# A change to a kernel

A Trainium2 kernel in Tile for eight cores. Each change is traced through the code before it is run; then its result is given, and at the end why.

## The inputs

From the reference program:

~~~python
D_MODEL = 1024
BATCH = 1
SEQ = 512
DEPTH = 1
GRID_W = 64
CTX_LEN = 256
HEAD_DIM = 64
N_HEADS = 16
N_KV_HEADS = 4
GROUP = N_HEADS // N_KV_HEADS
ATTN_W = N_HEADS * HEAD_DIM
KV_W = N_KV_HEADS * HEAD_DIM
WINDOW = 128
ATTN_BLOCK = 128
ATTN_SCALE = HEAD_DIM ** -0.5
ROPE_BASE = 10000.0
ROPE_PAIRS = HEAD_DIM // 4
POOL_WINDOWS = (2, 4, 8, 16)
N_POOL_GROUPS = len(POOL_WINDOWS)
POOL_W = D_MODEL
POOL_GROUP_W = POOL_W // N_POOL_GROUPS
IN_W = ATTN_W + 2 * KV_W + POOL_W + 2 * D_MODEL
SPLIT_POINTS = (ATTN_W, ATTN_W + KV_W, ATTN_W + 2 * KV_W,
                ATTN_W + 2 * KV_W + POOL_W, ATTN_W + 2 * KV_W + POOL_W + D_MODEL)
N_EXPERTS = 32
TOP_K = 4
D_FF = D_MODEL
SWIGLU_ALPHA = 1.702
SWIGLU_LIMIT = 7.0
EXPERT_BLOCK = 128
NORM_EPS = 1e-5
NEG_INF = -1e30
kernel_name = 'hybrid_dit_gqa_pool_moe_block'
_drawn_inputs = setup_float32
def setup_float32(seed: int = 0) -> dict:
    key = jax.random.key(0)
    ks = jax.random.split(key, 24)
    def nrm(k, shape, scale):
        return jax.random.normal(k, shape, jnp.float32) * scale
    D = D_MODEL
    return {
        'x': nrm(ks[0], (BATCH, SEQ, D), 1.0),
        'c': nrm(ks[1], (BATCH, D), 1.0),
        'ctx': nrm(ks[2], (BATCH, CTX_LEN, D), 1.0),
        'c_ctx': nrm(ks[3], (D,), 1.0),
        'w_ada': nrm(ks[4], (DEPTH, D, 6 * D), 0.5 * D ** -0.5),
        'b_ada': nrm(ks[5], (DEPTH, 6 * D), 0.02),
        'norm1_g': 1.0 + nrm(ks[6], (DEPTH, D), 0.02),
        'norm2_g': 1.0 + nrm(ks[7], (DEPTH, D), 0.02),
        'w_in': nrm(ks[8], (DEPTH, D, IN_W), D ** -0.5),
        'b_in': nrm(ks[9], (DEPTH, IN_W), 0.02),
        'attn_sink': nrm(ks[10], (DEPTH, N_HEADS), 0.5),
        'w_pool': nrm(ks[11], (DEPTH, N_POOL_GROUPS, POOL_GROUP_W, POOL_GROUP_W), POOL_GROUP_W ** -0.5),
        'pool_scale': 1.0 + nrm(ks[12], (DEPTH, POOL_W), 0.02),
        'w_attn_br': nrm(ks[13], (DEPTH, ATTN_W, D), ATTN_W ** -0.5),
        'w_pool_br': nrm(ks[14], (DEPTH, POOL_W, D), POOL_W ** -0.5),
        'w_out': nrm(ks[15], (DEPTH, D, D), D ** -0.5),
        'w_router': nrm(ks[16], (DEPTH, D, N_EXPERTS), D ** -0.5),
        'b_router': nrm(ks[17], (DEPTH, N_EXPERTS), 0.01),
        'w_gu': nrm(ks[18], (DEPTH, N_EXPERTS, D, 2 * D_FF), D ** -0.5),
        'b_gu': nrm(ks[19], (DEPTH, N_EXPERTS, 2 * D_FF), 0.02),
        'w_down': nrm(ks[20], (DEPTH, N_EXPERTS, D_FF, D), D_FF ** -0.5),
        'b_down': nrm(ks[21], (DEPTH, N_EXPERTS, D), 0.02),
        'final_g': 1.0 + nrm(ks[22], (D,), 0.02),
    }
def setup_float32(seed=0):
    import zlib
    import numpy as np
    out = dict(_drawn_inputs(seed))
    spreads = {}
    factors = {'ctx': 3.335,
     'norm1_g': 8.0,
     'norm2_g': 19.682,
     'b_in': 6.552,
     'attn_sink': 8.0,
     'pool_scale': 7.963,
     'b_router': 48.84,
     'b_gu': 42.091,
     'b_down': 64.0,
     'final_g': 8.326}
    for name, (base, spread) in spreads.items():
        noise = np.random.default_rng([zlib.crc32(name.encode()), seed]).standard_normal(out[name].shape)
        drawn = base * np.exp(spread * noise) if base else spread * noise
        out[name] = __import__('jax').numpy.asarray(drawn.astype(out[name].dtype))
    for name, factor in factors.items():
        out[name] = (out[name] * factor).astype(out[name].dtype)
    return out
def setup_inputs():
    return {k: jnp.asarray(v).astype(jnp.bfloat16) for k, v in setup_float32(0).items()}
~~~

## The kernel

This version passes the check below. Parts that the changes do not touch are left out, as marked.

~~~python
import numpy as np
import ml_dtypes
import concourse.bass as bass
import concourse.tile as tile
from concourse import mybir
bf = mybir.dt.bfloat16
f32 = mybir.dt.float32
AF = mybir.ActivationFunctionType
ALU = mybir.AluOpType
AX = mybir.AxisListType
CORES8 = ("core_a", "core_b", "hbm")
D = 1024
SEQ = 512
C = 96
NE = 4
SCALE = 64.0 ** -0.5
EPS = 1e-5
WINDOW_NS = 1400
def input_shard_spec():
    return {
        "w_attn_br": (None, None, CORES8),
        "w_pool_br": (None, None, CORES8),
# ... lines 23 to 25 left out
        "attn_sink": (None, CORES8),
        "w_gu": (None, CORES8, None, None),
        "b_gu": (None, CORES8, None),
        "w_down": (None, CORES8, None, None),
        "b_down": (None, CORES8, None),
    }
def _consts():
    n = 128
    i = np.arange(n)
    ident = np.eye(n, dtype=np.float32)
    rot = np.zeros((n, n), np.float32)
    for m in range(n):
        if (m % 32) < 16:
            rot[m + 16, m] = -1.0
        else:
            rot[m - 16, m] = 1.0
    t = np.arange(SEQ)
    row = (t // 64).astype(np.float32)
    col = (t % 64).astype(np.float32)
    inv = 10000.0 ** (-np.arange(16, dtype=np.float32) / 16)
    ang = np.zeros((64, SEQ), np.float32)
    for d in range(64):
        ang[d] = (row if d < 32 else col) * inv[d % 16]
# ... lines 49 to 53 left out
    ustrict = (i[:, None] < i[None, :]).astype(np.float32)
    ones = np.ones((n, n), np.float32)
    iota = np.tile(np.arange(C, dtype=np.float32)[None, :], (n, 1))
    a = np.concatenate([ident, ones, left, right, ustrict, iota], 1)
    f = np.concatenate([rot, cos, sin], 1).astype(np.float32)
    pool = np.zeros((4, n, 5, n), np.float32)
    for g, w in enumerate((2, 4, 8, 16)):
        h = w // 2
        B = np.zeros((SEQ, SEQ), np.float64)
        for tt in range(SEQ):
            lo, hi = max(tt - h, 0), min(tt + h, SEQ)
            B[tt, lo:hi] = 1.0 / (hi - lo)
            B[tt, tt] -= 1.0
        BT = B.T
        blk = lambda s, d_: BT[s * n:(s + 1) * n, d_ * n:(d_ + 1) * n]
        for j, (s, d_) in enumerate([(1, 1), (0, 0), (3, 3), (0, 1), (2, 1)]):
            pool[g, :, j, :] = blk(s, d_)
    c = lambda v: np.ascontiguousarray(v).astype(ml_dtypes.bfloat16)
    return c(a), np.ascontiguousarray(f), c(pool.reshape(4, n, 5 * n))
def kernel(tc, ins, outs):
    nc = tc.nc
    V, S, G, T = nc.vector, nc.scalar, nc.gpsimd, nc.tensor
# ... lines 76 to 80 left out
    GROUPS = [list(range(8))]
    SYNC = mybir.DependencyInfo(mybir.DependencyClass.Sync, mybir.DependencyReason.DATA)
    with (
        tc.tile_pool(name="per", bufs=1) as per,
        tc.tile_pool(name="ring", bufs=6) as ring,
        tc.tile_pool(name="ps", bufs=4, space=bass.MemoryType.PSUM) as ps,
        tc.tile_pool(name="ps2", bufs=2, space=bass.MemoryType.PSUM) as ps2,
    ):
        def bank(shape, dt=f32):
            return ps.tile(shape, dt, tag="b", name="b")
        def rsqrt(o, v, tmp):
            yi = o.bitcast(mybir.dt.int32)
            V.tensor_scalar(yi, v.bitcast(mybir.dt.int32), 1, None, ALU.arith_shift_right)
            V.tensor_scalar(yi, yi, -1.0, 1597463007.0, ALU.mult, ALU.add)
            for _ in range(2):
                V.scalar_tensor_tensor(tmp, o, -0.5, o, ALU.mult, ALU.mult)
                V.tensor_tensor(tmp, tmp, v, ALU.mult)
                V.scalar_tensor_tensor(o, tmp, 1.5, o, ALU.add, ALU.mult)
        def bank2(shape, dt=f32):
            return ps2.tile(shape, dt, tag="b2", name="b2")
        CA = per.tile([128, 128 * 5 + C], bf, name="CA")
        ident, ones, ML, MR, US = (CA[:, i * 128:(i + 1) * 128] for i in range(5))
        IOTA = CA[:, 640:640 + C]
        am_all = per.tile([128, 16, 512], bf, name="am_all")
        attn_all, merged_all = am_all[:, 0:8, :], am_all[:, 8:16, :]
        pool_all = per.tile([128, 8, 512], bf, name="pool_all")
        out_all = am_all[0:64].rearrange("p (r h) f -> p r (h f)", h=2)
        modA = per.tile([128, 8, 2, 2], f32, name="modA")
        modB = per.tile([128, 8, 4], f32, name="modB")
        st_all = per.tile([128, 8, 132], f32, name="st_all")
        x1_all = per.tile([128, 8, 64], f32, name="x1_all")
        cols = per.tile([128, 73], f32, name="cols")
        bgu = per.tile([128, 64], f32, name="bgu")
        bdn = per.tile([128, 1024], bf, name="bdn")
        x1T = per.tile([128, 512], f32, name="x1T")
        PW = per.tile([C, NE, 512], bf, name="PW")
        xg = per.tile([128, NE, 8, C], bf, name="xg")
        modx = per.tile([128, 4, 8], f32, name="modx")
        wq = []
        def chained_load(out, in_, ns):
            d = nc.sync.dma_start(out=out, in_=in_)
            after = 0
            for prev, pns in reversed(wq):
                if after >= WINDOW_NS:
                    tc.add_manual_dep(d.ins, prev.ins.name, SYNC, reason="stream window")
                    break
                after += pns
            wq.append((d, ns))
            return d
        nch = [0]
        late_pool = [None]
        def chunk(shape):
            i = nch[0]
            nch[0] += 1
            pool = ring if i < 6 or 14 <= i < 20 else late_pool[0]
            return pool.tile(shape, bf, tag="w", name="w")
        def load_expert(e):
            wg = ins["w_gu"][0, e].rearrange("(k p) f -> p k f", p=128)
            wd = ins["w_down"][0, e].rearrange("(k p) f -> p k f", p=128)
            parts = []
            for src, n in ((wg, 0), (wg, 2), (wg, 1), (wg, 3), (wd, 0), (wd, 1)):
                w = chunk([128, 8, 512])
                for z in range(4):
                    chained_load(w[:, 2 * z:2 * z + 2, :], src[:, 2 * z:2 * z + 2, n * 512:(n + 1) * 512], 795)
                parts.append(w)
            return parts
        cc_cm = tc.collective(
            replica_groups=GROUPS,
# ... lines 149 to 151 left out
        with cc_cm as cc:
            sm = cc.sems
            with tc.tile_pool(name="b2p", bufs=1) as b2:
                br_cm = tc.tile_pool(name="brp", bufs=1)
                br = br_cm.__enter__()
                ar_cm = tc.tile_pool(name="early", bufs=1, side="right")
                er = ar_cm.__enter__()
                cx = er.tile([128, 2, 8], bf, name="cx")
                nc.sync.dma_start(out=cx[:, 0, :], in_=ins["c"][0].rearrange("(p k) -> p k", k=8))
                nc.scalar.dma_start(out=cx[:, 1, :], in_=ins["c_ctx"][:].rearrange("(p k) -> p k", k=8))
                wadA = er.tile([128, 8, 256], bf, name="wadA", tag="wadA")
                wada = ins["w_ada"][0].rearrange("(p k) c -> p k c", k=8)
                chained_load(wadA[:], wada[:, :, bass.ds(pid * 256, 256)], 1556)
                rowA = er.tile([56, 128], bf, name="rowA")
                nc.scalar.dma_start(out=rowA[0:8, :], in_=ins["norm1_g"][0].rearrange("(a b) -> a b", b=128))
                nc.scalar.dma_start(out=rowA[8:56, :], in_=ins["b_ada"][0].rearrange("(a b) -> a b", b=128))
                nc.scalar.dma_start(out=CA[:], in_=ca_d[:, :])
                CF = er.tile([128, 1152], f32, name="CF")
                ROT, COS, SIN = CF[:, 0:128], CF[:, 128:640], CF[:, 640:1152]
                xin = er.tile([128, 6, 1024], bf, name="xin", tag="x12")
                rows = er.tile([17, 128], bf, name="rows")
                brow = er.tile([33, 576], bf, name="brow")
                G.memset(brow[:], 0.0)
                brr = er.tile([1, 34], bf, name="brr")
                shr = er.tile([128, 8, 33], bf, name="shr")
                G.memset(shr[:], 0.0)
                G.memset(bdn[:], 0.0)
                V1 = er.tile([128, 6, 65], bf, name="V1")
                V.memset(V1[:, :, 64:65], 1.0)
                KT = er.tile([65, 768], bf, name="KT")
                V.memset(KT[64:65, :], 1.0)
                stdr = er.tile([33, 768], bf, name="stdr")
                V.memset(stdr[:], 0.0)
                onef = br.tile([128, 1], bf, name="onef")
                V.memset(onef[:], 1.0)
                kcol = (pid // 2) * 64 + 1024
                vcol = (pid // 2) * 64 + 1280
                bin_ = ins["b_in"]
                win = er.tile([128, 8, 832], bf, name="win")
                wi = ins["w_in"][0].rearrange("(k p) c -> p k c", p=128)
                ldx = lambda t: chained_load(xin[:, t, :], ins["x"][0, t * 128:(t + 1) * 128, :] if t < 4 else ins["ctx"][0, (t - 4) * 128:(t - 3) * 128, :], 795)
                tiny = lambda o, i_: nc.sync.dma_start(out=o, in_=i_)
                for t in range(4):
                    ldx(t)
# ... lines 196 to 204 left out
                ldx(4)
                tiny(brr[:, 0:2], ins["attn_sink"][0:1, :])
                ldx(5)
                tiny(brow[0:1, 320:448], bin_[0:1, bass.ds(pid * 128 + 3584, 128)])
                chained_load(win[:, :, 256:320], wi[:, :, bass.ds(vcol, 64)], 728)
                tiny(brow[0:1, 448:576], bin_[0:1, bass.ds(pid * 128 + 2560, 128)])
                chained_load(win[:, :, 320:576], wi[:, :, bass.ds((pid // 2) * 256 + 1536, 256)], 1589)
                tiny(brr[:, 2:34], ins["b_router"][0:1, :])
                chained_load(win[:, :, 576:704], wi[:, :, bass.ds(pid * 128 + 3584, 128)], 1456)
                tiny(rows[0:8, :], ins["norm2_g"][0].rearrange("(a b) -> a b", b=128))
                chained_load(win[:, :, 704:832], wi[:, :, bass.ds(pid * 128 + 2560, 128)], 1456)
                tiny(rows[8:16, :], ins["final_g"][:].rearrange("(a b) -> a b", b=128))
                tiny(rows[16:17, :], ins["pool_scale"][0:1, :])
                poolB = er.tile([128, 5, 128], bf, name="poolB")
                chained_load(poolB[:].rearrange("p a b -> p (a b)"), cp_d[bass.ds(pid // 2, 1), :, :].rearrange("g p f -> (g p) f"), 496)
                wpool = er.tile([128, 2, 128], bf, name="wpool")
                chained_load(wpool[:], ins["w_pool"][0, 0].rearrange("(a p) d -> p a d", p=128), 364)
                wadB = ring.tile([128, 8, 512], bf, tag="w", name="wadB")
                chained_load(wadB[:], wada[:, :, bass.ds(pid * 512 + 2048, 512)], 3144)
                wab = br.tile([128, 8, 128], bf, name="wab")
                wpb = br.tile([128, 8, 128], bf, name="wpb")
                wout = br.tile([128, 8, 128], bf, name="wout")
                wr = br.tile([128, 8, 32], bf, name="wr")
                for t_, nm in ((wpb, "w_pool_br"), (wab, "w_attn_br"), (wout, "w_out")):
                    chained_load(t_[:], ins[nm][0].rearrange("(k p) c -> p k c", p=128), 1456)
                chained_load(wr[:], ins["w_router"][0].rearrange("(k p) e -> p k e", p=128), 448)
                gurow = er.tile([64, 128], bf, name="gurow")
                tiny(gurow[:], ins["b_gu"][0].rearrange("e (j p) -> (e j) p", p=128))
                tiny(bdn[0:4, :], ins["b_down"][0])
                Wt = [load_expert(0)]
                ET = mybir.EngineType
                ms_cm = tc.manual_schedule(engines={ET.PE, ET.Activation, ET.DVE})
                ms_cm.__enter__()
                wz = br.tile([128, 512], bf, name="wz")
                V.memset(wz[:], 0.0)
                def warm(n):
                    p = bank([128, 512])
                    for _ in range(n):
                        T.matmul(p[:], wz[:, 0:128], wz[:], start=True, stop=True)
                warm(8)
                th = er.tile([128, 16], f32, name="th")
                cflat = cx[:].rearrange("p v k -> p (v k)")
                S.activation(th[:], cflat, AF.Tanh, scale=0.5)
                V.tensor_scalar(th[:], th[:], 0.5, 0.5, ALU.mult, ALU.add)
                scf = er.tile([128, 2, 8], f32, name="scf")
                V.tensor_tensor(scf[:].rearrange("p v k -> p (v k)"), th[:], cflat, ALU.mult)
                sc = er.tile([128, 2, 2, 8], bf, name="sc")
                V.tensor_copy(sc[:, 0], scf[:])
                V.tensor_tensor(sc[:, 1], scf[:], sc[:, 0], ALU.subtract)
                pr = bank([128, 56], bf)
                T.transpose(pr[:], rowA[:], ident[0:56, 0:56])
                V.tensor_copy(cols[:, 0:56], pr[:])
                pa = bank([128, 2, 4])
# ... lines 258 to 260 left out
                mA0 = er.tile([128, 2, 2], f32, name="mA0")
                V.tensor_copy(mA0[:], pa[:, :, 0:2])
                mA = er.tile([128, 2, 2], f32, name="mA")
                V.tensor_tensor(mA[:], mA0[:], pa[:, :, 2:4], ALU.add)
                inc = cc.remote_dma_broadcast_einops(modA[:], mA[:], remote_sem=sm[0], repeat="R p a b -> S p R a b")
                ssq = er.tile([128, 6], f32, name="ssq")
                rs1 = er.tile([128, 6], f32, name="rs1")
                rtmp = er.tile([128, 6], f32, name="rtmp")
                std = er.tile([128, 6], bf, name="std")
                rsh = er.tile([128, 2, 6], bf, name="rsh")
                xT = er.tile([128, 8, 768], bf, name="xT")
                jk = er.tile([128, 1024], bf, name="jk", tag="t1")
                rsB = er.tile([128, 768], f32, name="rsB")
                cosr = er.tile([128, 512], f32, name="cosr")
                sinr = er.tile([128, 512], f32, name="sinr")
                gs1 = er.tile([128, 2, 8], f32, name="gs1")
                wc = er.tile([128, 8, 128], bf, name="wc")
                ws = er.tile([128, 8, 320], bf, name="ws", tag="wadA")
                bro = er.tile([33, 576], bf, name="bro")
                def xtrans(t):
                    p = bank([128, 8, 128], bf)
                    for k in range(8):
                        T.transpose(p[:, k, :], xin[:, t, k * 128:(k + 1) * 128], ident)
                    return p
                def xsq(t):
                    S.activation(jk[:], xin[:, t, :], AF.Square, accum_out=ssq[:, t:t + 1])
                def stats_ops(a, b):
                    o, v, tmp = rs1[:, a:b], ssq[:, a:b], rtmp[:, a:b]
                    oi, vi = o.bitcast(mybir.dt.int32), v.bitcast(mybir.dt.int32)
                    ops = [lambda: V.tensor_scalar(v, v, 1.0 / D, EPS, ALU.mult, ALU.add),
                           lambda: V.tensor_scalar(oi, vi, 1, None, ALU.arith_shift_right),
                           lambda: V.tensor_scalar(oi, oi, -1.0, 1597463007.0, ALU.mult, ALU.add)]
                    for _ in range(2):
                        ops += [lambda: V.scalar_tensor_tensor(tmp, o, -0.5, o, ALU.mult, ALU.mult),
                                lambda: V.tensor_tensor(tmp, tmp, v, ALU.mult),
                                lambda: V.scalar_tensor_tensor(o, tmp, 1.5, o, ALU.add, ALU.mult)]
                    ops += [lambda: V.tensor_copy(rsh[:, 0, a:b], o),
                            lambda: V.tensor_tensor(std[:, a:b], v, o, ALU.mult),
                            lambda: V.tensor_tensor(rsh[:, 1, a:b], o, rsh[:, 0, a:b], ALU.subtract)]
                    return ops
                def weave(*lists):
                    lists = [list(l) for l in lists]
                    while any(lists):
                        for l in lists:
                            if l:
                                l.pop(0)()
# ... lines 307 to 336 left out
                V.tensor_copy(b5[:, 4:6, 1, :], b5[:, 6:8, 0, :])
                def scale(lo, hi):
                    return [lambda k=k: V.tensor_scalar(ws[:, k, lo:hi], win[:, k, lo:hi], gs1[:, 0, k:k + 1], None, ALU.mult) for k in range(8)]
                def proj(w, c0, n, lo, hi):
                    p = bank([n, hi - lo])
                    for k in range(8):
                        T.matmul(p[:], w[:, k, c0:c0 + n], xT[:, k, lo:hi], start=(k == 0), stop=False)
                    return p
                def proj_bias(p, b0, n, lo, hi):
                    T.matmul(p[:], bro[:, b0:b0 + n], stdr[:, lo:hi], start=False, stop=True)
                n4 = lambda ap: ap.rearrange("p (n q) -> p n q", n=4)
                Q2 = er.tile([65, 4, 2, 128], bf, name="Q2")
# ... lines 349 to 371 left out
                raw = er.tile([128, 512], f32, tag="raw", name="raw")
                S.copy(raw[:], pq[:])
                t1 = er.tile([128, 512], f32, tag="t1", name="t1")
                t2 = er.tile([128, 512], f32, tag="t2", name="t2")
# ... lines 376 to 390 left out
                t1 = er.tile([128, 512], f32, tag="t1", name="t1")
                t2 = er.tile([128, 512], f32, tag="t2", name="t2")
# ... lines 393 to 404 left out
                nsink = er.tile([128, 2], f32, name="nsink")
                psink = er.tile([128, 2], f32, name="psink")
                brb = br.tile([128, 32], f32, name="brb")
# ... lines 408 to 410 left out
                un = er.tile([128, 4, 256], bf, name="un")
                def vcproj():
                    p = bank([128, 2, 64])
                    for t in (4, 5):
                        for k in range(8):
                            T.matmul(p[:, t - 4, :], xT[:, k, t * 128:(t + 1) * 128], wc[:, k, 64:128], start=(k == 0), stop=False)
                        T.matmul(p[:, t - 4, :], stdr[:, t * 128:(t + 1) * 128], bro[:, 256:320], start=False, stop=True)
                    V.tensor_tensor(V1[:, 4:6, 0:64], p[:], rs1[:, 4:6].unsqueeze(2).to_broadcast([128, 2, 64]), ALU.mult)
                def vuproj(t):
                    p = bank([128, 320])
                    T.matmul(p[:], xT[:, 0, t * 128:(t + 1) * 128], win[:, 0, 256:576], start=True, stop=False)
                    T.matmul(p[:, 0:64], stdr[:, t * 128:(t + 1) * 128], bro[:, 256:320], start=False, stop=False)
                    for k in range(1, 8):
                        T.matmul(p[:], xT[:, k, t * 128:(t + 1) * 128], win[:, k, 256:576], start=False, stop=(k == 7))
                    V.tensor_scalar(V1[:, t, 0:64], p[:, 0:64], rs1[:, t:t + 1], None, ALU.mult)
                    S.activation(un[:, t, :], p[:, 64:320], AF.Copy, scale=rs1[:, t:t + 1])
                attn = er.tile([128, 512], bf, name="attn")
                att = {}
                def band(n):
                    return max(n - 1, 0), min(n + 1, 3) + 1
                def pass1(n):
                    lo, hi = band(n)
                    nl = hi - lo
                    H = nl * 64 + 128
                    mx = er.tile([128, 2], f32, tag="mx", name="mx", bufs=2)
# ... lines 436 to 451 left out
                    nm = er.tile([128, 2], bf, tag="nm", name="nm", bufs=2)
                    V.scalar_tensor_tensor(nm[:], mx[:], -1.0, nsink[:], ALU.mult, ALU.min)
                    att[n] = nm
                def pass1b(n):
                    nm = att[n]
                    pn = bank([65, 2, 128])
                    for a in range(2):
                        T.matmul(pn[:, a, :], nm[:, a:a + 1].to_broadcast([128, 65]), ident, start=True, stop=True)
                    V.tensor_copy(Q2[64:65, n, :, :], pn[64:65])
                    es = er.tile([128, 2], f32, tag="es", name="es", bufs=2)
                    V.tensor_tensor(es[:], nm[:], psink[:], ALU.add)
                    S.activation(es[:], es[:], AF.Exp, scale=SCALE)
                    att[n] = es
                def pass2(n):
                    lo, hi = band(n)
                    kts = [4, 5] + list(range(lo, hi))
                    PT = er.tile([128, 5, 2, 128], bf, tag="PT", name="PT", bufs=2)
# ... lines 469 to 481 left out
                def pv(n):
                    es, PT, kts = att[n]
                    po = bank([128, 2, 65])
                    for a in range(2):
                        for i, kt in enumerate(kts):
                            T.matmul(po[:, a, :], PT[:, i, a, :], V1[:, kt, :], start=(i == 0), stop=(i == len(kts) - 1))
                    V.tensor_tensor(es[:], es[:], po[:, :, 64], ALU.add)
                    V.reciprocal(es[:], es[:])
                    an = er.tile([128, 2, 64], bf, tag="an", name="an", bufs=2)
                    V.tensor_tensor(an[:], po[:, :, 0:64], es[:].unsqueeze(2).to_broadcast([128, 2, 64]), ALU.mult)
                    att[n] = an
                def fin(n):
                    p = bank([128, 128], bf)
                    T.transpose(p[:], att[n][:].rearrange("p a d -> p (a d)"), ident)
                    V.tensor_copy(attn[:, n * 128:(n + 1) * 128], p[:])
                def send_attn(h):
                    return cc.remote_dma_broadcast_einops(attn_all[:, :, h * 256:(h + 1) * 256], attn[:, h * 256:(h + 1) * 256], remote_sem=sm[2 if h == 0 else 9], repeat="R p f -> S p R f")
# ... lines 499 to 532 left out
                pr2 = bank([128, 17], bf)
                T.transpose(pr2[:], rows[:], ident[0:17, 0:17])
                V.tensor_copy(cols[:, 56:73], pr2[:])
                diff = er.tile([128, 2, 512], bf, name="diff")
                for ct in range(2):
                    p = bank([128, 512])
                    for t in range(4):
                        o = p[:, t * 128:(t + 1) * 128]
                        lst = [(t, 1 if t == 0 else 2 if t == 3 else 0)]
                        if t > 0:
                            lst.append((t - 1, 3))
                        if t < 3:
                            lst.append((t + 1, 4))
                        for i, (src, bi) in enumerate(lst):
                            T.matmul(o, un[:, src, ct * 128:(ct + 1) * 128], poolB[:, bi, :], start=(i == 0), stop=(i == len(lst) - 1), skip_group_check=True)
                    S.copy(diff[:, ct, :], p[:])
                pm = bank([128, 512])
                for ct in range(2):
                    T.matmul(pm[:], wpool[:, ct, :], diff[:, ct, :], start=(ct == 0), stop=(ct == 1))
                pl = er.tile([128, 512], bf, name="pl")
# ... lines 553 to 555 left out
                for g, c0 in ((0, 704), (1, 576)):
                    p = proj(win, c0, 128, 0, 512)
                    proj_bias(p, c0 - 256, 128, 0, 512)
                    t_ = br.tile([128, 512], f32, name=f"sg{g}")
                    V.tensor_tensor(t_[:], p[:], rsB[:, 0:512], ALU.mult)
                    S.activation(t_[:], t_[:], AF.Tanh, scale=0.5)
                    sg.append(t_)
                xsT = br.tile([128, 512], bf, name="xsT")
                V.tensor_copy(xsT[:], xT[:, bass.ds(pid, 1), 0:512].rearrange("p a b -> p (a b)"))
# ... lines 565 to 570 left out
                mB = br.tile([128, 4], f32, name="mB")
                mB0 = br.tile([128, 4], f32, name="mB0")
# ... lines 573 to 575 left out
                pg = bank([128, 64], bf)
                T.transpose(pg[:], gurow[:], ident[0:64, 0:64])
                V.tensor_copy(bgu[:], pg[:])
                ar_cm.__exit__(None, None, None)
                late_cm = tc.tile_pool(name="late", bufs=8, side="right", reuse_waits="tile")
                late_pool[0] = late_cm.__enter__()
                Wt.append(load_expert(1))
                def warmb(n):
                    p = bank2([128, 512])
                    for _ in range(n):
                        T.matmul(p[:], wz[:, 0:128], wz[:], start=True, stop=True)
                mg = br.tile([128, 512], bf, name="mg")
                im = []
# ... lines 589 to 597 left out
                for h in range(2):
# ... lines 599 to 603 left out
                    V.tensor_tensor(mg[:, hs], sg[0][:, hs], sg[1][:, hs], ALU.add)
                    im.append(cc.remote_dma_broadcast_einops(merged_all[:, :, hs], mg[:, hs], remote_sem=sm[3 if h == 0 else 10], repeat="R p f -> S p R f"))
                cc.wait_inc(sm[8], ib, acquire=[modB[:]])
                V.tensor_tensor(modx[:].rearrange("p a b -> p (a b)"), modB[:].rearrange("p r j -> p (r j)"), cols[:, 24:56], ALU.add)
                my = br.tile([128, 8], f32, name="my")
                V.tensor_copy(my[:, 0:3], modx[:, 0:3, bass.ds(pid, 1)].rearrange("p a b -> p (a b)"))
                V.tensor_copy(my[:, 3:4], cols[:, 56:64][:, bass.ds(pid, 1)])
                V.tensor_scalar(my[:, 4:5], my[:, 2:3], 1.0, my[:, 3:4], ALU.add, ALU.mult)
                wrs = br.tile([128, 32], bf, name="wrs")
                V.tensor_copy(wrs[:], wr[:, bass.ds(pid, 1), :].rearrange("p a b -> p (a b)"))
                shb = br.tile([128, 8, 128], bf, name="shb")
                V.tensor_copy(shb[:], modx[:, 1, :].unsqueeze(2).to_broadcast([128, 8, 128]))
                pc0 = bank([128, 32])
                for k in range(8):
                    T.matmul(pc0[:], shb[:, k, :], wr[:, k, :], start=(k == 0), stop=(k == 7))
                c0 = br.tile([128, 32], f32, name="c0")
                V.tensor_tensor(c0[:], pc0[:], brb[:], ALU.add)
                warmb(7)
                sq = br.tile([128, 512], bf, name="sq")
                yh = br.tile([128, 2, 512], bf, name="yh")
                py = bank([128, 4, 128], bf)
                yn = br.tile([128, 512], bf, name="yn")
                st = br.tile([128, 2, 66], f32, name="st")
                ist = []
                for h in range(2):
# ... lines 629 to 633 left out
                    V.scalar_tensor_tensor(x1T[:, hs], po_[:], my[:, 0:1], xsT[:, hs], ALU.mult, ALU.add)
                    S.activation(yh[:, 0, hs], x1T[:, hs], AF.Copy, scale=my[:, 4:5])
                    S.activation(sq[:, hs], x1T[:, hs], AF.Square)
                    V.scalar_tensor_tensor(yh[:, 1, hs], x1T[:, hs], my[:, 4:5], yh[:, 0, hs], ALU.mult, ALU.subtract)
                    pst = bank([128, 2, 33])
                    for t in range(2):
                        ts_ = slice(h * 256 + t * 128, h * 256 + t * 128 + 128)
                        T.transpose(py[:, 2 * h + t, :], yh[:, 0, ts_], ident)
                        T.matmul(pst[:, t, 32:33], sq[:, ts_], onef[:], start=True, stop=True, skip_group_check=True)
                        for j in range(2):
                            T.matmul(pst[:, t, 0:32], yh[:, j, ts_], wrs[:], start=(j == 0), stop=(j == 1), skip_group_check=True)
                    V.tensor_copy(st[:, h, :], pst[:].rearrange("p a b -> p (a b)"))
                    ist.append(cc.remote_dma_broadcast_einops(st_all[:, :, h * 66:(h + 1) * 66], st[:, h, :], remote_sem=sm[4 if h == 0 else 11], repeat="R p f -> S p R f"))
                    S.copy(yn[:, hs], py[:, 2 * h:2 * h + 2, :].rearrange("p a b -> p (a b)"))
                    if h == 0:
                        warmb(2)
# ... lines 650 to 652 left out
                tot = br.tile([128, 4, 32], f32, name="tot")
                rs2 = br.tile([128, 4], f32, name="rs2")
                vr2 = br.tile([128, 2, 4], f32, name="vr2")
                sv = st_all[:].rearrange("p r (t f) -> p t f r", t=4)
                for h in range(2):
                    t2_ = slice(2 * h, 2 * h + 2)
                    cc.wait_inc(sm[4 if h == 0 else 11], ist[h], acquire=[st_all[:, :, h * 66:(h + 1) * 66]])
                    V.tensor_reduce(vr2[:, 0, t2_], sv[:, t2_, 32, :], AX.X, ALU.add)
                    if h == 0:
                        V.tensor_reduce(tot[:, t2_, :], sv[:, t2_, 0:32, :], AX.X, ALU.add)
                V.tensor_scalar(vr2[:, 0], vr2[:, 0], 1.0 / D, EPS, ALU.mult, ALU.add)
                V.tensor_reduce(tot[:, 2:4, :], sv[:, 2:4, 0:32, :], AX.X, ALU.add)
                rsqrt(rs2[:], vr2[:, 0], vr2[:, 1])
                L = br.tile([128, 4, 32], f32, name="L")
                for t in range(4):
                    V.scalar_tensor_tensor(L[:, t, :], tot[:, t, :], rs2[:, t:t + 1], c0[:], ALU.mult, ALU.add)
                Lm = b2.tile([128, 4, 4], f32, name="Lm")
                V.tensor_copy(Lm[:], L[:, :, bass.ds(pid * 4, 4)])
                m8 = b2.tile([128, 4, 8], f32, name="m8")
                for t in range(4):
                    V.max(m8[:, t, :], L[:, t, :])
                mk = b2.tile([128, 4, 4], bf, name="mk")
                V.tensor_tensor(mk[:], Lm[:], m8[:, :, 3:4].to_broadcast([128, 4, 4]), ALU.is_ge)
                rk = b2.tile([128, 4, 4], f32, name="rk")
                V.tensor_tensor(rk[:], mk[:], rs2[:].unsqueeze(2).to_broadcast([128, 4, 4]), ALU.mult)
                ppos = bank([128, 4, 4])
                for t in range(4):
                    for t0 in range(t):
                        T.matmul(ppos[:, t, :], ones, mk[:, t0, :], start=(t0 == 0), stop=False, skip_group_check=True)
                    T.matmul(ppos[:, t, :], US, mk[:, t, :], start=(t == 0), stop=True, skip_group_check=True)
                pos = b2.tile([128, 4, 4], f32, name="pos")
                V.tensor_copy(pos[:], ppos[:])
                warmb(2)
                oh = b2.tile([128, NE, 4, C], bf, name="oh")
                ow = b2.tile([128, NE, 4, C], bf, name="ow")
                h2 = attn_all.rearrange("p r (t d) -> p r t d", t=4)
                def onehot(e):
                    for t in range(4):
                        V.tensor_scalar(oh[:, e, t, :], IOTA, pos[:, t, e:e + 1], rk[:, t, e:e + 1], ALU.is_equal, ALU.mult)
                def gather(e):
                    for hf in range(2):
                        p = bank([128, 4, C])
                        for k in range(4):
                            for t in range(4):
                                T.matmul(p[:, k, :], h2[:, hf * 4 + k, t, :], oh[:, e, t, :], start=(t == 0), stop=(t == 3))
                        V.tensor_tensor(xg[:, e, hf * 4:hf * 4 + 4, :], p[:], modx[:, 1, hf * 4:hf * 4 + 4].unsqueeze(2).to_broadcast([128, 4, C]), ALU.add)
                onehot(0)
                onehot(1)
                cc.wait_inc(sm[5], iyn, acquire=[attn_all])
                gather(0)
                gather(1)
                ms_cm.__exit__(None, None, None)
                e4 = b2.tile([128, 4, 4], f32, name="e4")
                V.tensor_tensor(e4[:], m8[:, :, 0:4], m8[:, :, 0:1].to_broadcast([128, 4, 4]), ALU.subtract)
                S.activation(e4[:], e4[:], AF.Exp)
                den = b2.tile([128, 4], f32, name="den")
                V.tensor_reduce(den[:], e4[:], AX.X, ALU.add)
                V.reciprocal(den[:], den[:])
                ge = b2.tile([128, 4, 4], f32, name="ge")
                V.tensor_tensor(ge[:], Lm[:], m8[:, :, 0:1].to_broadcast([128, 4, 4]), ALU.subtract)
                S.activation(ge[:], ge[:], AF.Exp)
                V.tensor_tensor(ge[:], ge[:], mk[:], ALU.mult)
                V.tensor_tensor(ge[:], ge[:], den[:].unsqueeze(2).to_broadcast([128, 4, 4]), ALU.mult)
                def pw(e):
                    for t in range(4):
                        G.tensor_scalar(ow[:, e, t, :], IOTA, pos[:, t, e:e + 1], ge[:, t, e:e + 1], ALU.is_equal, ALU.mult)
                    p = bank([C, 512], bf)
                    for t in range(4):
                        T.transpose(p[:, t * 128:(t + 1) * 128], ow[:, e, t, :], ident)
                    S.copy(PW[:, e, :], p[:])
                br_cm.__exit__(None, None, None)
                with tc.tile_pool(name="work", bufs=2, reuse_waits="tile") as work:
                    y = work.tile([C, NE, 1024], bf, name="y", tag="y", bufs=1)
                    for e in range(2, NE):
                        Wt.append(load_expert(e))
                    sel = work.tile([128, NE, C], bf, tag="sel", name="sel", bufs=1)
                    V.tensor_scalar(sel[:], ident[:, 0:NE].unsqueeze(2).to_broadcast([128, NE, C]), 2.0, None, ALU.mult)
                    yc = work.tile([128, 8, 512], bf, tag="yc", name="yc", bufs=1)
                    def up(e):
                        wt = Wt[e]
                        act = work.tile([128, 8, C], bf, tag="act", name="act")
                        xe = xg[:, e]
                        for hf in range(2):
                            pgl = []
                            for part in range(2):
                                p = bank([128, 4, C])
                                w = wt[2 * hf + part]
                                for j in range(4):
                                    for k in range(8):
                                        T.matmul(p[:, j, :], w[:, k, j * 128:(j + 1) * 128], xe[:, k, :], start=(k == 0), stop=(k == 7))
                                pgl.append(p)
                            bg = bgu[:, e * 16 + hf * 4: e * 16 + hf * 4 + 4].unsqueeze(2).to_broadcast([128, 4, C])
                            bl = bgu[:, e * 16 + 8 + hf * 4: e * 16 + 8 + hf * 4 + 4].unsqueeze(2).to_broadcast([128, 4, C])
                            g_ = work.tile([128, 4, C], bf, tag="g_", name="g_")
                            l_ = work.tile([128, 4, C], bf, tag="l_", name="l_")
                            t_ = work.tile([128, 4, C], bf, tag="t_", name="t_")
                            V.tensor_tensor(g_[:], pgl[0][:], bg, ALU.add)
                            V.tensor_scalar(g_[:], g_[:], 7.0, None, ALU.min)
                            S.activation(t_[:], g_[:], AF.Tanh, scale=0.851)
                            V.tensor_tensor(l_[:], pgl[1][:], bl, ALU.add)
                            V.tensor_scalar(l_[:], l_[:], 7.0, -7.0, ALU.min, ALU.max)
                            V.scalar_tensor_tensor(t_[:], t_[:], 1.0, g_[:], ALU.add, ALU.mult)
                            V.scalar_tensor_tensor(act[:, hf * 4:hf * 4 + 4, :], l_[:], 1.0, t_[:], ALU.add, ALU.mult)
                        return act
                    def down(e, act):
                        py2 = bank2([C, 2, 512])
                        for h in range(2):
                            T.matmul(py2[:, h, :], sel[:, e, :], bdn[:, h * 512:(h + 1) * 512], start=True, stop=False)
                            for f in range(8):
                                T.matmul(py2[:, h, :], act[:, f, :], Wt[e][4 + h][:, f, :], start=False, stop=(f == 7))
                            S.activation(y[:, e, h * 512:(h + 1) * 512], py2[:, h, :], AF.Copy, scale=0.5)
                    ms2 = tc.manual_schedule(engines={ET.PE})
                    ms2.__enter__()
                    a0 = up(0)
                    onehot(2)
                    gather(2)
                    down(0, a0)
                    a1 = up(1)
                    onehot(3)
                    gather(3)
                    down(1, a1)
                    a2 = up(2)
                    for e in range(NE):
                        pw(e)
                    down(2, a2)
                    a3 = up(3)
                    for k in range(8):
                        p = bank([128, 512])
                        for e2 in range(3):
                            T.matmul(p[:], y[:, e2, k * 128:(k + 1) * 128], PW[:, e2, :], start=(e2 == 0), stop=(e2 == 2))
                        S.activation(yc[:, k, :], p[:], AF.Copy, scale=modx[:, 3, k:k + 1])
                    down(3, a3)
                    ms2.__exit__(None, None, None)
                    iy = 0
                    pav = pool_all[:].rearrange("p r (k t) -> p r k t", k=8)
                    for k in range(8):
                        p = bank([128, 512])
                        T.matmul(p[:], y[:, 3, k * 128:(k + 1) * 128], PW[:, 3, :], start=True, stop=True)
                        V.scalar_tensor_tensor(yc[:, k, :], p[:], modx[:, 3, k:k + 1], yc[:, k, :], ALU.mult, ALU.add)
                        if k % 4 == 3:
                            ks = slice(k - 3, k + 1)
                            iy += cc.remote_dma_broadcast_einops(pav[:, :, ks, :], yc[:, ks, :], remote_sem=sm[6], rearrange="R p k (S t) -> S p R k t")
                    cc.wait_inc(sm[6], ix + iy, acquire=[x1_all[:], pool_all[:]])
                    pf = bank([128, 512])
                    for r in range(8):
                        T.matmul(pf[:], ident, pool_all[:, r, :], start=(r == 0), stop=(r == 7))
                    x2 = work.tile([128, 8, 64], f32, tag="x2", name="x2", bufs=1)
                    V.tensor_tensor(x2[:], pf[:].rearrange("p (k t) -> p k t", k=8), x1_all[:], ALU.add)
                    sq2 = work.tile([128, 8, 64], bf, tag="sq2", name="sq2", bufs=1)
                    S.activation(sq2[:], x2[:], AF.Square)
                    pss = bank([128, 64])
                    for k in range(8):
                        T.matmul(pss[:], ones, sq2[:, k, :], start=(k == 0), stop=(k == 7))
                    r3 = work.tile([128, 64], f32, tag="r3", name="r3", bufs=1)
                    vr3 = work.tile([128, 2, 64], f32, tag="vr3", name="vr3", bufs=1)
                    V.tensor_scalar(vr3[:, 0], pss[:], 1.0 / D, EPS, ALU.mult, ALU.add)
                    rsqrt(r3[:], vr3[:, 0], vr3[:, 1])
                    xf = work.tile([128, 8, 64], f32, tag="xf", name="xf", bufs=1)
                    V.tensor_tensor(xf[:], x2[:], cols[:, 64:72].unsqueeze(2).to_broadcast([128, 8, 64]), ALU.mult)
                    xo = work.tile([128, 8, 64], bf, tag="xo", name="xo", bufs=1)
                    V.tensor_tensor(xo[:], xf[:], r3[:].unsqueeze(1).to_broadcast([128, 8, 64]), ALU.mult)
                    pz = bank([64, 1024], bf)
                    for k in range(8):
                        T.transpose(pz[:, k * 128:(k + 1) * 128], xo[:, k, :], ident)
                    zo = work.tile([64, 1024], bf, tag="zo", name="zo", bufs=1)
                    S.copy(zo[:, 0:512], pz[:, 0:512])
                    V.tensor_copy(zo[:, 512:1024], pz[:, 512:1024])
                    inc = cc.remote_dma_broadcast_einops(out_all, zo[:], remote_sem=sm[7], repeat="R p f -> S p R f")
                    cc.wait_inc(sm[7], inc, acquire=[out_all])
                late_cm.__exit__(None, None, None)
        nc.sync.dma_start(out=outs[0][0].rearrange("(r p) f -> p r f", p=64), in_=out_all)
~~~

## The check

Each version is built for the chip and then run in the instruction-level simulator with its race detector on. The run must end, and the outputs must be finite and agree with the reference within bounds. A version can fail by a data race, a semaphore race, a deadlock, NaN or inf, wrong values, a read of memory that it has not written, or a refusal by the build. The simulator fills memory that was never written with NaN and refuses most reads of bytes that still belong to an earlier tile. Tile gives a tile its slot at its first write; tiles of one tag take their slots in the order in which the code first writes them, while other ready work may be reordered; a deadlock over slots is found when the kernel is built. The race detector takes semaphore waits and drains, with what follows from them, as order. Queue order serves between TensorE's matmuls and transposes, except in the row-tile case below; on another engine it does not order a compute instruction's write after an earlier compute instruction's read, whatever the distance. It also counts as data races, when nothing orders them, two engines on one PSUM bank and 32-partition quadrant, reads included; two matmuls from different row tiles of one tiling mode into one bank and quadrant; and two Pool instructions in which different Q7 cores both read or both write the same 16 partitions, the cores being counted from each operand's start partition. A wait on an engine's compute instruction covers its earlier compute instructions. Most reads of SBUF or PSUM bytes last written under another tensor's name are refused, padding included.

## Change 1, to the kernel above

~~~diff
--- before.py
+++ after.py
@@ -121,7 +121,7 @@
             d = nc.sync.dma_start(out=out, in_=in_)
             after = 0
             for prev, pns in reversed(wq):
-                if after >= WINDOW_NS:
+                if after >= (WINDOW_NS):
                     tc.add_manual_dep(d.ins, prev.ins.name, SYNC, reason="stream window")
                     break
                 after += pns
@@ -690,14 +690,25 @@
                     for t in range(4):
                         V.tensor_scalar(oh[:, e, t, :], IOTA, pos[:, t, e:e + 1], rk[:, t, e:e + 1], ALU.is_equal, ALU.mult)
                 def gather(e):
+                    gather_to(xg[:, e], oh[:, e])
+                def gather_to(dst, o_):
                     for hf in range(2):
                         p = bank([128, 4, C])
                         for k in range(4):
                             for t in range(4):
-                                T.matmul(p[:, k, :], h2[:, hf * 4 + k, t, :], oh[:, e, t, :], start=(t == 0), stop=(t == 3))
-                        V.tensor_tensor(xg[:, e, hf * 4:hf * 4 + 4, :], p[:], modx[:, 1, hf * 4:hf * 4 + 4].unsqueeze(2).to_broadcast([128, 4, C]), ALU.add)
+                                T.matmul(p[:, k, :], h2[:, hf * 4 + k, t, :], o_[:, t, :], start=(t == 0), stop=(t == 3))
+                        V.tensor_tensor(dst[:, hf * 4:hf * 4 + 4, :], p[:], modx[:, 1, hf * 4:hf * 4 + 4].unsqueeze(2).to_broadcast([128, 4, C]), ALU.add)
                 onehot(0)
                 onehot(1)
+                pcnt = bank([128, 4])
+                for t in range(4):
+                    T.matmul(pcnt[:], ones, mk[:, t, :], start=(t == 0), stop=(t == 3))
+                cmax = b2.tile([128, 1], f32, name="cmax")
+                V.tensor_reduce(cmax[:], pcnt[:], AX.X, ALU.max)
+                cint = b2.tile([128, 1], mybir.dt.int32, name="cint")
+                V.tensor_copy(cint[:], cmax[:])
+                pj = b2.tile([128, 4, 4], f32, name="pj")
+                V.tensor_copy(pj[:], pos[:])
                 cc.wait_inc(sm[5], iyn, acquire=[attn_all])
                 gather(0)
                 gather(1)
@@ -729,9 +740,9 @@
                     V.tensor_scalar(sel[:], ident[:, 0:NE].unsqueeze(2).to_broadcast([128, NE, C]), 2.0, None, ALU.mult)
                     yc = work.tile([128, 8, 512], bf, tag="yc", name="yc", bufs=1)
                     def up(e):
-                        wt = Wt[e]
+                        return up_with(e, Wt[e], xg[:, e])
+                    def up_with(e, wt, xe):
                         act = work.tile([128, 8, C], bf, tag="act", name="act")
-                        xe = xg[:, e]
                         for hf in range(2):
                             pgl = []
                             for part in range(2):
@@ -754,13 +765,54 @@
                             V.scalar_tensor_tensor(t_[:], t_[:], 1.0, g_[:], ALU.add, ALU.mult)
                             V.scalar_tensor_tensor(act[:, hf * 4:hf * 4 + 4, :], l_[:], 1.0, t_[:], ALU.add, ALU.mult)
                         return act
+                    def overflow():
+                        n_tok = nc.values_load(cint[0:1, 0:1], min_val=0, max_val=SEQ)
+                        with tc.If(n_tok > C):
+                            with tc.For_i(1, (SEQ + C - 1) // C, 1):
+                                V.tensor_scalar(pj[:], pj[:], -float(C), None, ALU.add)
+                                for e in range(NE):
+                                    overflow_expert(e)
+                    def overflow_expert(e):
+                        wg = ins["w_gu"][0, e].rearrange("(k p) f -> p k f", p=128)
+                        wd = ins["w_down"][0, e].rearrange("(k p) f -> p k f", p=128)
+                        scr = ring.tile([128, 8, 512], bf, tag="w", name="w")[:].rearrange("p k f -> p (k f)")
+                        xo_ = scr[:, 0:8 * C].rearrange("p (k c) -> p k c", k=8)
+                        oo = scr[:, 768:768 + 4 * C].rearrange("p (t c) -> p t c", t=4)
+                        wo = scr[:, 1152:1152 + 4 * C].rearrange("p (t c) -> p t c", t=4)
+                        PWo = scr[0:C, 1536:2048]
+                        yo = scr[0:C, 2048:3072]
+                        wt = []
+                        for src, n in ((wg, 0), (wg, 2), (wg, 1), (wg, 3)):
+                            w = ring.tile([128, 8, 512], bf, tag="w", name="w")
+                            nc.sync.dma_start(out=w[:], in_=src[:, :, n * 512:(n + 1) * 512])
+                            wt.append(w)
+                        for t in range(4):
+                            V.tensor_scalar(oo[:, t, :], IOTA, pj[:, t, e:e + 1], rk[:, t, e:e + 1], ALU.is_equal, ALU.mult)
+                            V.tensor_scalar(wo[:, t, :], IOTA, pj[:, t, e:e + 1], ge[:, t, e:e + 1], ALU.is_equal, ALU.mult)
+                        gather_to(xo_, oo)
+                        pt = bank([C, 512], bf)
+                        for t in range(4):
+                            T.transpose(pt[:, t * 128:(t + 1) * 128], wo[:, t, :], ident)
+                        S.copy(PWo, pt[:])
+                        act = up_with(e, wt, xo_)
+                        for n in range(2):
+                            w = ring.tile([128, 8, 512], bf, tag="w", name="w")
+                            nc.sync.dma_start(out=w[:], in_=wd[:, :, n * 512:(n + 1) * 512])
+                            wt.append(w)
+                        down_with(e, act, wt, lambda h: yo[:, h * 512:(h + 1) * 512])
+                        for k in range(8):
+                            p = bank([128, 512])
+                            T.matmul(p[:], yo[:, k * 128:(k + 1) * 128], PWo, start=True, stop=True)
+                            V.scalar_tensor_tensor(yc[:, k, :], p[:], modx[:, 3, k:k + 1], yc[:, k, :], ALU.mult, ALU.add)
                     def down(e, act):
+                        down_with(e, act, Wt[e], lambda h: y[:, e, h * 512:(h + 1) * 512])
+                    def down_with(e, act, wt, dst):
                         py2 = bank2([C, 2, 512])
                         for h in range(2):
                             T.matmul(py2[:, h, :], sel[:, e, :], bdn[:, h * 512:(h + 1) * 512], start=True, stop=False)
                             for f in range(8):
-                                T.matmul(py2[:, h, :], act[:, f, :], Wt[e][4 + h][:, f, :], start=False, stop=(f == 7))
-                            S.activation(y[:, e, h * 512:(h + 1) * 512], py2[:, h, :], AF.Copy, scale=0.5)
+                                T.matmul(py2[:, h, :], act[:, f, :], wt[4 + h][:, f, :], start=False, stop=(f == 7))
+                            S.activation(dst(h), py2[:, h, :], AF.Copy, scale=0.5)
                     ms2 = tc.manual_schedule(engines={ET.PE})
                     ms2.__enter__()
                     a0 = up(0)
@@ -781,6 +833,7 @@
                         for e2 in range(3):
                             T.matmul(p[:], y[:, e2, k * 128:(k + 1) * 128], PW[:, e2, :], start=(e2 == 0), stop=(e2 == 2))
                         S.activation(yc[:, k, :], p[:], AF.Copy, scale=modx[:, 3, k:k + 1])
+                    overflow()
                     down(3, a3)
                     ms2.__exit__(None, None, None)
                     iy = 0
~~~

### Trace

1. Diff, in order.
   - `WINDOW_NS` gains parentheses.
   - `gather` delegates to `gather_to(dst, o_)`: tag "b" banks, `h2`, `modx`.
   - New after `onehot(1)`: bank `pcnt`, and b2 tiles `cmax`, `cint`, `pj`.
   - `up` delegates to `up_with(e, wt, xe)`.
   - New `overflow` and `overflow_expert`: `tc.If`, `tc.For_i`, ring tag "w", `act`, banks b and b2, `yc`.
   - `down` delegates to `down_with`.
   - `overflow()` sits between the partial combine into `yc` and `down(3, a3)`.

2. Parentheses: `after >= (WINDOW_NS)` is the same comparison against 1400. The load chain is unchanged.

3. `gather(e)` passes `xg[:, e]`, shape [128, 8, C], and `oh[:, e]`, shape [128, 4, C]. `dst[:, hf*4:hf*4+4, :]` and `o_[:, t, :]` name the old bytes. For hf=1, k=3, t=3 the read is `h2[:, 7, 3, :]`, as before. `up(0)` likewise hands over `Wt[0]` and `xg[:, 0]`. `down(e, act)` gives `Wt[e]` and a lambda yielding `y[:, e, h*512:(h+1)*512]`. In `down_with` the name `wt` is the parameter, so `wt[4 + h]` is entry 4 or 5. The main path computes the same values.

4. `pcnt` is [128, 4] f32, 16 bytes in one bank. Four matmuls use `ones` [128,128] and `mk[:, t, :]` [128,4], with start at t=0 and stop at t=3. This is one group with nothing else in the bank. The result is each local expert's token count, repeated on all partitions. Could the extra bank block PE's manual order? Its only reader, `V.tensor_reduce(cmax...)`, follows directly and depends only on those matmuls. `ppos` was already copied to `pos`. The bank frees before `cc.wait_inc(sm[5])`, so no cycle forms. The operands are bf16 SBUF inputs for PE and one PSUM input for VectorE, which are legal.

5. `cint` is an int32 copy of an integer no larger than 512, so it is exact. `pj` copies all 64 bytes of `pos`. Both are written on every path before the `If`. `cmax`, `cint` and `pj` add 72 bytes raw per partition, small even after padding. They live in b2, which stays open past `br_cm.__exit__`. The overflow code also needs `rk`, `ge` (b2), `modx`, `bgu`, `bdn`, `CA` (per), and `sel`, `yc` (work). None belongs to the closed br pool. `rs2`, which is in br, is already folded into `rk`.

6. Trip counts: `(512 + 95) // 96 = 6`, so `For_i(1, 6, 1)` runs five times. Trip 1 subtracts 96: position 96 becomes 0 and 191 becomes 95. Trip 3 covers 288..383, and trip 5 covers 480..575. Positions below 96 go negative and never match `IOTA`. Is a token that did not choose the expert picked up? Its `rk` and `ge` carry the factor `mk` = 0, so it contributes zero. The arithmetic is right if the branch is taken. If no count exceeds 96, `n_tok > C` is false and the main result stands unchanged. The expected count is 512·4/32 = 64. The page does not give the largest count, but either branch should give valid values.

7. Ring slots before overflow: wadB plus expert 0 gives seven tiles over six slots. Expert 2 uses chunks 12..17, with 14..17 in ring. Expert 3 uses 18..23, with 18 and 19 in ring. At `overflow()` the ring therefore holds expert 2's last four parts and expert 3's first two. Does `down(3)` still need one? It reads `Wt[3][4]` and `[5]`, chunks 22 and 23, which are in late. Ring chunks 18 and 19 are entries 0 and 1, last read in `up(3)`, and expert 2's were last read in `up(2)` or `down(2)`. All six are free when the `If` starts.

8. One overflow expert makes seven ring tiles. By first write these are four up-weights (DMA), then `scr` (written through `oo`), making five slots. After `up_with`, `wd` part 0 can take the sixth slot. Part 1 needs a released one. Up-weight 0 has had its last read in `up_with`, while `scr` stays live for `yo` and `PWo`. Slots come from a free pool, so live `scr` does not force a wait. The next expert begins with all seven tiles dead or dying on earlier reads. No cycle appears.

9. `act` has bufs=2 and `a3` is live across the whole branch. `a2` ended at `down(2)`, so overflow expert 0 takes that slot. Expert 1 takes it again once `down_with` of expert 0 has read it. `a3`'s slot is never demanded under free-pool assignment. A strict rotation would demand it and deadlock, so this is the sharpest point, but the allocator is described as handing out free slots. `g_`, `l_`, `t_` are dead after each half. `py2` is 4096 bytes, two banks, twice, plus four "b" banks: eight in all, unchanged.

10. Layout of `scr` (4096 elements): `xo_` 0..767, `oo` 768..1151, `wo` 1152..1535, `PWo` 1536..2047, `yo` 2048..3071. There is no overlap. Each part is written in full over its named partitions before it is read: `xo_` by both halves, `PWo` by `S.copy` from `pt`, and `yo` by two activations. The weight order wg 0, 2, 1, 3 matches `wt[2 * hf + part]`. The final matmul contracts 96 partitions, [96,128] against [96,512], one bank. `pt` is [96,512] bf16, 1024 bytes, a transpose of matching dtype.

11. Does a remote write collide with overflow reading `h2`? `attn_all` shares memory with `out_all`, which peers write at the end. A peer sends there only after its `cc.wait_inc(sm[6], ix + iy...)`, which needs this core's `yc` sends. Those sends follow the `yc` updates made after the overflow gathers. The order holds with or without the branch. No collective lies inside the `If`, so cores taking different branches do not unbalance `sm` counts.

12. Loop carry: `pj` and `yc` are read and rewritten on every trip. The back edge is a full drain and all-engine barrier, and Tile supplies the waits inside the body. The main loop's initial write to `yc` precedes the branch, and expert 3 is added after it. All eight k slices are covered.

13. Does `tc.If` fit inside `manual_schedule(engines={ET.PE})` and the open collective? An `If` is scheduled as a discrete unit and PE is already in written order, so the printed lines show no conflict.

14. Weighing: no certain fault was found. The riskiest new access is the second `act` allocation while `a3` is live, together with `scr` in the six-slot ring. It is closed by free-pool slots and by `down_with` being the last reader of each overflow `act`. Builder handling of control flow in the manual region remains a smaller doubt. The forecast is a pass.

Verdict before the run: it passes the check (chance of passing: 75 in 100).

### Result

The version deadlocked.

~~~text
concourse.bass_interp.DeadlockException: Deadlock detected!
Tile act_2286 (needed by I-2213, BassTileConditionalBlock from kernel.py::770) is waiting for a slot of tag 'act' (without tag= or offset=, a tile's tag is its name) of pool 'work' (bufs=2); only 1 of that tag's slots is held (by act_2006), but this control-flow block can't start until as many are free as its body uses.
If the tiles on a line above must be live at the same time, raise bufs= for their tag or give some of them another tag.
Core 0, ins I-3272, InstMatmult from kernel.py::812 deadlocked waiting for instruction I-2213, BassTileConditionalBlock from kernel.py::770 to start in instruction I-3272
Core 0, ins I-3272, InstMatmult from kernel.py::812 deadlocked waiting for instruction I-3227, InstMatmult from kernel.py::812 to start in instruction I-3272
Core 0, ins I-3273, InstMatmult from kernel.py::814 deadlocked waiting for instruction I-3272, InstMatmult from kernel.py::812 to start in instruction I-3273
Core 0, ins I-3273, InstMatmult from kernel.py::814 deadlocked waiting for instruction I-3227, InstMatmult from kernel.py::812 to start in instruction I-3273
Core 0, ins I-3274, InstMatmult from kernel.py::814 deadlocked waiting for instruction I-3273, InstMatmult from kernel.py::814 to start in instruction I-3274
Core 0, ins I-3275, InstMatmult from kernel.py::814 deadlocked waiting for instruction I-3274, InstMatmult from kernel.py::814 to start in instruction I-3275
Core 0, ins I-3276, InstMatmult from kernel.py::814 deadlocked waiting for instruction I-3275, InstMatmult from /op
~~~

## Trying a fix

The message says that the conditional block I-2213 (kernel.py::770) cannot start until tag "act" of pool `work`, bufs=2, has as many free slots as its body uses. The body calls `up_with` for four experts, so `act_2286` and its successors claim both slots. One is held by `act_2006`, which is `a3` from `up(3)`. Its last reads are in `down(3, a3)`, written after the added `overflow()` line, and PE's manual order keeps matmuls I-3272 and I-3273 (lines 812 and 814) behind the block: a cycle. The message is cut after "/op". Step 9 counted slots tile by tile, but a block reserves them whole. A repair must end `a3` before the block. Swapping the two calls does so without more SBUF. No printed tile of the body's other tags is live across it.

~~~diff
--- before.py
+++ after.py
@@ -834,6 +834,6 @@
                             T.matmul(p[:], y[:, e2, k * 128:(k + 1) * 128], PW[:, e2, :], start=(e2 == 0), stop=(e2 == 2))
                         S.activation(yc[:, k, :], p[:], AF.Copy, scale=modx[:, 3, k:k + 1])
+                    down(3, a3)
                     overflow()
-                    down(3, a3)
                     ms2.__exit__(None, None, None)
                     iy = 0
~~~

After `down(3, a3)` both "act" slots, both `bank2` slots and all six ring slots can be released before the block. `overflow()` still follows the first write of `yc` and precedes the last combine and the sends, so the sums stay whole. The remaining risks are the same whole-block reservation for tag "b", if a later combine bank were taken first, and a build fault of the loop inside the manual region. Code order of first writes speaks against the former. Chance of passing: 77 in 100.

The patched version passed the check.

The pass confirms that the swap cures the cycle, though the patched version was not run on a chip. It only exchanges two calls in PE's written order, and every part of the change stays. The pass does not show which arm of the `If` was taken. "A repair must end `a3` before the block" is too strong: a tag of its own for the body's `act` would also separate them, at the price of SBUF.

## Why change 1 failed

The rule is in the message, here for tiles first written in the block: a control-flow block cannot start until as many slots of a tag are free as its body uses. Before the change no block stood between `a3 = up(3)` and `down(3, a3)`. Each `act` was released by its own `down`, so two slots were enough in straight-line code even with PE kept in written order.

On a chip. The build stops while the instructions are being ordered, so no program exists and nothing reaches a chip.

The trace in hindsight. Step 9 went wrong. It found the right tile, "`a3` is live across the whole branch", then closed with "`a3`'s slot is never demanded under free-pool assignment". That assumed the body takes slots one at a time, as straight-line code does. Step 13 noted that an `If` is scheduled as a discrete unit but did not apply this to slots: the block starts only when as many slots of the tag are free as its body uses, here both for its four `act` tiles. Its conclusion that the printed lines show no conflict is therefore false: PE's written order put the last reads of `a3` behind the block.

Step 8 tested the ring the same per-tile way, yet its conclusion stands: step 7 has all six ring slots free at entry, and the patched version passes with the same ring use. Step 9's "strict rotation" was a hypothetical that the failure does not need. Step 14 ranked this place as riskiest but closed it with the same assumption.

To carry over. When a Tile control-flow block is inserted, count for each tag all the tiles first written in its body, at most bufs, against the slots free at entry. Where they fall short, check that enough outside holders can be released before the block, which means that their last uses do not wait for it.
